# A change to a kernel

A Trainium2 kernel in raw Bass for eight cores. Each change is traced through the code before it is run; then its result is given, and at the end why.

## The inputs

From the reference program:

~~~python
D_MODEL = 1024
BATCH = 4
SEQ = 4096
DEPTH = 2
FOURIER_GROUPS = 4
FOURIER_GROUP_DIM = D_MODEL // 8
FOURIER_WIDTH = FOURIER_GROUPS * FOURIER_GROUP_DIM
DIFF_HEADS = 4
DIFF_QK_DIM = D_MODEL // 16
DIFF_V_DIM = 2 * DIFF_QK_DIM
DIFF_WIDTH = DIFF_HEADS * DIFF_V_DIM
DIFF_QK_WIDTH = DIFF_HEADS * 2 * DIFF_QK_DIM
EVEN_IN_WIDTH = FOURIER_WIDTH + 2 * DIFF_QK_WIDTH + DIFF_WIDTH
EVEN_MIX_WIDTH = FOURIER_WIDTH + DIFF_WIDTH
Q_BLOCK = 128
REL_BUCKETS = 32
REL_MAX_DIST = 128
SGU_CHUNK = 128
SGU_GROUPS = 8
SGU_WIDTH = D_MODEL
SGU_GROUP_DIM = SGU_WIDTH // SGU_GROUPS
D_FF = ((-(-8 * D_MODEL // 3) + 255) // 256) * 256
RMS_EPS = 1e-6
N_EVEN = (DEPTH + 1) // 2
N_ODD = DEPTH // 2
kernel_name = 'hybrid_fourier_diffattn_sgu_encoder'
def setup_inputs(seed: int = 0) -> dict:
    key = jax.random.key(seed)
    ks = jax.random.split(key, 20)
    f32 = jnp.float32
    nrm = lambda k, shape, scale: jax.random.normal(k, shape, f32) * scale
    gain = lambda k, shape: 1.0 + 0.02 * jax.random.normal(k, shape, f32)
    return {
        'x': jax.random.normal(ks[0], (BATCH, SEQ, D_MODEL), f32),
        'rel_bias_table': nrm(ks[1], (REL_BUCKETS, DIFF_HEADS), 0.5),
        'norm_mix_g': gain(ks[2], (DEPTH, D_MODEL)),
        'norm_ffn_g': gain(ks[3], (DEPTH, D_MODEL)),
        'even_w_in': nrm(ks[4], (N_EVEN, D_MODEL, EVEN_IN_WIDTH), D_MODEL ** -0.5),
        'even_w_out': nrm(ks[5], (N_EVEN, EVEN_MIX_WIDTH, D_MODEL), EVEN_MIX_WIDTH ** -0.5),
        'diff_lambda': nrm(ks[6], (N_EVEN, 4, DIFF_QK_DIM), 0.1),
        'diff_subln_g': gain(ks[7], (N_EVEN, DIFF_V_DIM)),
        'odd_w_uv': nrm(ks[8], (N_ODD, D_MODEL, 2 * SGU_WIDTH), D_MODEL ** -0.5),
        'odd_v_norm_g': gain(ks[9], (N_ODD, SGU_WIDTH)),
        'odd_w_s': nrm(ks[10], (N_ODD, SGU_GROUPS, SGU_CHUNK, SGU_CHUNK), SGU_CHUNK ** -0.5),
        'odd_b_s': gain(ks[11], (N_ODD, SGU_GROUPS, SGU_CHUNK)),
        'odd_w_out': nrm(ks[12], (N_ODD, SGU_WIDTH, D_MODEL), SGU_WIDTH ** -0.5),
        'ffn_w1': nrm(ks[13], (DEPTH, D_MODEL, D_FF), D_MODEL ** -0.5),
        'ffn_w3': nrm(ks[14], (DEPTH, D_MODEL, D_FF), D_MODEL ** -0.5),
        'ffn_w2': nrm(ks[15], (DEPTH, D_FF, D_MODEL), D_FF ** -0.5),
        'final_norm_g': gain(ks[16], (D_MODEL,)),
    }
~~~

## The kernel

This version passes the check below. Parts that the changes do not touch are left out, as marked.

~~~python
import math
import numpy as np
import ml_dtypes
from contextlib import ExitStack
import concourse.bass as bass
import concourse.mybir as mybir
from concourse.bass_utils import run_bass_kernel_spmd
F32 = mybir.dt.float32
BF16 = mybir.dt.bfloat16
I32 = mybir.dt.int32
AF = mybir.ActivationFunctionType
ALU = mybir.AluOpType
D = 1024
S = 4096
NB = 4
DFF = 2816
NJ = DFF // 128
NP = NJ // 2
EPS = 1e-6
LAM_INIT0 = 0.8 - 0.6 * math.exp(-0.3 * 0)
class Count:
# ... lines 22 to 26 left out
    def up(self, *key):
        self.n += 1
        self.book[(self.name,) + key] = self.n
        return self.sem, 1
    def up16(self, *key):
        self.n += 16
        self.book[(self.name,) + key] = self.n
        return self.sem, 16
    def has(self, *key):
        return (self.name,) + key in self.book
    def at(self, *key):
        if self.book["counted"]:
            return self.sem, self.book[(self.name,) + key]
        return self.sem, self.book.get((self.name,) + key, 1)
    def now(self):
        return self.sem, self.n
# ... lines 43 to 46 left out
    def wait_ge(self, sem, n):
        if self.height.get(id(sem), 0) < n:
            self.height[id(sem)] = n
            self.eng.wait_ge(sem, n)
class Banks:
# ... lines 52 to 61 left out
    def take_two(self, *key):
        self.n += self.n % 2
        b, old0 = self.take(*key)
        _, old1 = self.take(*key)
# ... lines 66 to 71 left out
OSL = (slice(0, 2048, 4), slice(2, 2048, 4), slice(1, 1024, 2), slice(1025, 2048, 2))
# ... lines 73 to 76 left out
            1: [(3 + i, 9 + 4 * i) for i in range(6)],
            2: [(7 + i, 9 + 4 * i) for i in range(6)],
            3: [(16, 5), (11, 9), (12, 13), (13, 17), (14, 21), (31, 25), (15, 29)]}
# ... lines 80 to 86 stand in the diff
    return 16 * (t // 2) + PAIRS[g][t % 2]
def key_order(qc):
    near_at = {p: kt for kt, p in NEAR_POS[qc]}
# ... lines 90 to 110 left out
def side_plan():
    queue = []
    for c in range(4):
        queue += [("dft", c, fi) for fi in range(4)] + ([("skip", 1)] if c < 3 else [])
# ... lines 115 to 117 left out
    count = {"dft": 8, "q2": 8, "k2": 8, "v2": 16, "k3": 8, "q3": 8, "op0": 4, "op1": 4, "at": 4, "nt": 8}
# ... lines 119 to 124 left out
    rows = []
# ... lines 126 to 158 left out
    return rows, [("at", 3, 3)] + queue + [("op1", t, p) for t in range(12, 16) for p in range(3)]
# ... lines 160 to 165 left out
def build_pass(nc, book):
    def din(name, shape, dt=F32):
        return nc.dram_tensor(name, list(shape), dt, kind="ExternalInput").ap()
    x = din("x", [S, D])
    w_in_d = din("w_in", [D, 2048])
    w_out0_d = din("w_out0", [D, D])
    w_uv_d = din("w_uv", [D, 2048])
    w_out1_d = din("w_out1", [D, D])
    w1_d = [din("w1_%d" % l, [D, DFF]) for l in range(2)]
    w3_d = [din("w3_%d" % l, [D, DFF]) for l in range(2)]
    w2_d = [din("w2_%d" % l, [DFF, D]) for l in range(2)]
# ... lines 177 to 181 left out
    dft_d = din("dft", [4, 2, 1024, 512], BF16)
    cheb_d = din("cheb", [128, 128], BF16)
    jrev_d = din("jrev", [128, 128], BF16)
    wown_d = din("wown", [128, 4, 1152])
    woth_d = din("woth", [128, 4, 3, 512])
# ... lines 187 to 192 stand in the diff
    es = ExitStack()
    with es:
        arena = es.enter_context(nc.sbuf_tensor("arena", [128, 431 * 256], BF16))
        psum = es.enter_context(nc.psum_tensor("psum", [128, 4096], F32))
        def count(name):
            return Count(nc, es, name, book)
        def view(off_kib, shape, dt):
            esz = 2 if dt == BF16 else 4
            n = 1
            for s_ in shape[1:]:
                n *= s_
            o = int(off_kib * 512)
            a = arena[:, o:o + n * esz // 2]
            if dt == F32:
                a = a.bitcast(F32)
            if len(shape) == 3:
                a = a.rearrange("p (a b) -> p a b", a=shape[1])
            elif len(shape) == 4:
                a = a.rearrange("p (a b c) -> p a b c", a=shape[1], b=shape[2])
            return a
# ... lines 213 to 223 left out
        wside_in = {nm: count("w%s_in" % nm) for nm in ("k2", "q2", "k3", "q3", "v23", "oa")}
        wfs_in = [count("wfs%d_in" % i) for i in range(4)]
        eb_in = count("eb_in")
# ... lines 227 to 232 stand in the diff
        wuv_in = [count("wuv%d_in" % cb) for cb in range(4)]
        wo1_in = count("wo1_in")
        gate_in = [count("wsT_in"), count("bsb_in"), count("gvT_in")]
# ... lines 236 to 245 left out
        grp = count("matmul_group")
        ev_act = count("bank_emptied_act")
        ev_dve = count("bank_emptied_dve")
        lam_exp = count("lam_exp")
        logits = count("logits")
# ... lines 251 to 257 left out
        side = count("side_item")
# ... lines 259 to 262 left out
        gate_sum = count("gate_sum")
        gate_mul = count("gate_mul")
        snap = count("partial_copied")
# ... lines 266 to 272 stand in the diff
                return None
            if key[0] in ("Y0", "Y1", "Z0", "Z1"):
                return block_sum.at("11" if key[0][0] == "Y" else "12", int(key[0][1]), *key[1:])
            if key[0] == "W1":
                return gated.at("21", *key[1:])
            return ev_act.at(*key) if ev_act.has(*key) else ev_dve.at(*key)
# ... lines 279 to 324 left out
        wv23 = view(189, [128, 8, 256], BF16)
# ... lines 326 to 328 left out
        w_oa = view(72, [128, 4, 1024], BF16)
# ... lines 330 to 339 left out
        hn2 = [view(o_, [128, 1024], BF16) for o_ in (108, 110)]
        hnT_ = view(84, [128, 8, 1024], BF16)
        T1, T2, T4 = (view(o_, [128, 4, 512], BF16) for o_ in (100, 104, 108))
        B11, B12 = hnT_[:, 0:4, 0:512], hnT_[:, 0:4, 512:1024]
        B21, B22 = hnT_[:, 4:8, 0:512], hnT_[:, 4:8, 512:1024]
# ... lines 345 to 353 stand in the diff
        w_uv = {0: view(179, [128, 8, 512], BF16), 2: view(133, [128, 8, 512], BF16), 3: view(189, [128, 8, 512], BF16)}
        w_o1 = [view(64 + 2 * kk, [128, 1024], BF16) for kk in range(8)]
        uT = view(112, [128, 8, 1024], BF16)
        yT = view(147, [128, 8, 1024], BF16)
        vn = [view(163 + 2 * i, [128, 1024], BF16) for i in range(8)]
        wsTf = view(141, [128, 8, 128], F32)
        wsr = [view(o_, [128, 8, 128], BF16) for o_ in (145, 211)]
        bsb = view(80, [128, 8, 128], F32)
        svt = view(207, [128, 8, 128], F32)
        gfin = view(141, [128, 1024], F32)
        ot = [view(o_, [128, 1024], F32) for o_ in (133, 137, 189, 193)]
        oh = [view(207 + 2 * i, [128, 512], F32) for i in range(2)]
        Lq = [psum[:, 0:1024], psum[:, 1024:2048]]
        own4 = hnT.rearrange("p k (f t c) -> p k f t c", f=2, t=16)
        banks = Banks(book)
        def raw_of(a):
            return (a - 8) % 3 if a >= 8 else (2 if a == 1 else 3)
# ... lines 371 to 374 left out
        def tensor():
# ... lines 376 to 378 left out
            def enter(*key):
                b, old = banks.take(*key)
                if old is not None and old[0] != "warm":
                    pe.wait_ge(*emptied(old))
                return b
            def warm_up(n):
# ... lines 385 to 388 left out
                for _ in range(n):
                    mm(bank(b, 256), lhsT=ident, rhs=warm, start=True, stop=True)
            def turn(n):
                b = enter("tr", n)
                pe.wait_ge(*normed.at("in", n))
                for kk in range(8):
                    i = nc.tensor.transpose(out=bank_bf(b)[:, kk * 128:(kk + 1) * 128], in_=hn[n % 3][:, kk * 128:(kk + 1) * 128], identity=ident)
# ... lines 396 to 447 left out
            def fold(a):
# ... lines 449 to 562 left out
            def side_work(item, lo, hi, n, b):
# ... lines 564 to 587 left out
                for m in range(lo, hi):
# ... lines 589 to 601 left out
                    elif kind == "v2":
                        t, kk = m // 8, m % 8
# ... lines 604 to 645 left out
            def free_bank(*key):
                b, old = banks.take(*key)
                if old is not None:
# ... lines 649 to 652 left out
                    else:
                        pe.wait_ge(*emptied(old))
                return b
            def turn_nt(st, t):
                b = free_bank("nt", st, t)
                pe.wait_ge(*normed.at("nt", st, t))
                for kk in range(8):
                    i = nc.tensor.transpose(out=bank_bf(b)[:, kk * 128:(kk + 1) * 128], in_=nt_slot(st, t)[:, kk * 128:(kk + 1) * 128], identity=ident)
                i.then_inc(*grp.up("nt", st, t))
            def up(l, blk):
                st = 4 * l + blk
                tail = list(SIDE_TAIL) if st == 0 else []
                for p in range(NP):
                    sl = (blk * NP + p) % 2
                    W, Y, Z = [0, 0], [0, 0], [0, 0]
                    def product(name, w, b, first, left, right):
                        for kk in range(4):
                            i = mm(bank(b), lhsT=left[:, kk, :], rhs=right[:, kk, :], start=(first and kk == 0), stop=(kk == 3), skip_group_check=True)
                        i.then_inc(*grp.up(name, w, l, blk, p))
                    for w in range(2):
                        W[w] = free_bank("W%d" % w, l, blk, p)
                        pe.wait_ge(*w13_in[sl][w].at(l, blk * NP + p))
# ... lines 675 to 703 stand in the diff
            def down(l, blk):
                st = NT_AFTER.get((l, blk))
                for g in range(16):
# ... lines 707 to 711 left out
                    for j in range(NJ):
                        if g == 0 and j == 0:
                            pe.wait_ge(*gated.at("12", l, blk, NP - 2))
                        if g in (0, 4) and j == 20:
                            pe.wait_ge(*gated.at("21" if g == 0 else "12", l, blk, NP - 1))
                        i = mm(bank(b), lhsT=GT[j][:, t * 128:(t + 1) * 128], rhs=W2h[half][j], start=(j == 0), stop=(j == NJ - 1))
# ... lines 718 to 720 left out
            def gate_v(blk, t):
                for half in range(2):
                    b = free_bank("gv", blk, t, half)
                    pe.wait_ge(*wuv_in[2 + half].at())
                    pe.wait_ge(*emptied(("nt", 2 + blk, t)))
                    for kk in range(8):
                        i = mm(bank(b), lhsT=hnT_[:, kk, t * 128:(t + 1) * 128], rhs=w_uvk[2 + half][kk], start=(kk == 0), stop=(kk == 7))
                    i.then_inc(*grp.up("gv", blk, t, half))
            def gate_u(blk, c):
                for tc in range(2):
                    b = free_bank("gu", blk, c, tc)
                    pe.wait_ge(*wuv_in[c // 4].at())
# ... lines 733 to 915 left out
                    square(hres[:, tile, :], 4 + st % 2, i).then_inc(*sq.up("nt", st, i))
            def take_nt(st, t):
                take(("nt", st, t), hnT_[:, :, t * 128:(t + 1) * 128], bank_bf(banks.of("nt", st, t)).rearrange("p (a b) -> p a b", a=8))
            def up(l, blk):
                nst = 4 * l + 1 if blk == 0 else 2 if l == 0 else None
                for p in range(NP):
                    at = (l, blk, p)
                    before = (l, blk, p - 1) if p else (l, blk - 1, NP - 1) if blk else (l - 1, 1, NP - 1) if l else None
                    def copy_part(i, w, name):
                        act.wait_ge(*grp.at(name, w, *at))
                        if before is not None:
                            act.wait_ge(*gated.at(("11", "12", "22")[i - 1], *before))
                        nc.scalar.copy(out=part[w][i - 1], in_=bank(banks.of("W%d" % w, *at))).then_inc(*snap.up(str(i), w, *at))
                    def silu_part(i, block):
                        act.wait_ge(*block_sum.at(block, 0, *at))
                        nc.scalar.activation(out=part[0][i - 1], in_=part[0][i - 1], func=AF.Silu).then_inc(*silu_set.up(block, *at))
                    copy_part(1, 0, "P1")
                    copy_part(1, 1, "P1")
                    silu_part(1, "11")
                    copy_part(2, 0, "P6")
                    copy_part(2, 1, "P6")
                    copy_part(3, 0, "P7")
                    silu_part(3, "22")
                    copy_part(3, 1, "P7")
                    act.wait_ge(*grp.at("P4", 0, *at))
                    if before is not None:
                        act.wait_ge(*gated.at("21", *before))
                    nc.scalar.activation(out=sil21, in_=bank(banks.of("W0", *at)), func=AF.Silu).then_inc(*ev_act.up("W0", *at))
                    silu_part(2, "12")
                    if nst is not None and p >= NP - 4:
                        i = 2 * (p - NP + 4)
                        squares_nt(nst, (i, i + 1))
# ... lines 948 to 1003 left out
        def vector():
            dve = Queue(nc.vector)
            V = nc.vector
            def newton(st, n, inv_d, *key):
                SS, X, Y, T = (a[:, 0:n] for a in stat_set(st))
# ... lines 1009 to 1068 left out
            def fold(a):
# ... lines 1070 to 1076 left out
                V.tensor_tensor(out=Zf[:, 8 + a, 264:516], in0=lo[:, 260:512], in1=bk[:, 260:512], op=ALU.add).then_inc(*ev_dve.up("fold", a))
# ... lines 1078 to 1171 left out
            V.tensor_tensor(out=Zf[0:1, 0, 0:260], in0=rowz[0:1], in1=rowb[0:1, 0:260], op=ALU.add).then_inc(*row_set.up("add"))
# ... lines 1173 to 1213 left out
            def epilogue(it):
# ... lines 1215 to 1234 left out
                for qt in range(4):
                    O0 = Osb[:, qt * 129:qt * 129 + 128]
                    dve.wait_ge(*vch.now())
                    V.scalar_tensor_tensor(out=junkD, in0=O0, scalar=1.0, in1=O0, op0=ALU.mult, op1=ALU.mult, accum_out=stat_set(st)[0][:, qt:qt + 1]).then_inc(*vch.up())
                    yield
                dve.wait_ge(*vch.now())
                yield from newton(st, 4, 1.0 / 128, "o_rstd", it)
                dve.wait_ge(*vch.at("gsub"))
                if it >= 1:
                    dve.wait_ge(*side.at("at", *ITERS[it - 1]))
# ... lines 1245 to 1249 left out
            def steps(gen, n):
                for _ in range(n):
                    next(gen, None)
            def wf_piece(fi, half):
                hs_ = slice(half * 512, (half + 1) * 512)
                for i in range(2):
                    dve.wait_ge(*wfs_in[2 * (fi % 2) + i].at(fi))
                dve.wait_ge(*side.at("v2", 15))
                V.tensor_tensor(out=w_of[:, fi, hs_], in0=wfs[2 * (fi % 2)][:, hs_], in1=wfs[2 * (fi % 2) + 1][:, hs_], op=(ALU.add if fi < 2 else ALU.subtract)).then_inc(*wf_sum.up(fi, half))
            def apply_nt(st, t):
                dve.wait_ge(*gain_in.at("nt", st))
                dve.wait_ge(*vch.at("nt_rstd", st))
                if st == 0 and t >= 1:
                    dve.wait_ge(*side.at("nt", t - 1))
                elif t >= 2:
                    dve.wait_ge(*grp.at("nt", st, t - 2))
# ... lines 1266 to 1283 stand in the diff
                for G in (2 * c, 2 * c + 1):
                    if 268 <= G <= 308 and (G - 268) % 12 in (0, 4):
                        wf_piece((G - 268) // 12, (G - 268) % 12 // 4)
                    if 436 <= G <= 450 and G % 2 == 0:
                        i_ = (G - 436) // 2
                        dve.wait_ge(*ev_dve.at("op1", i_, 2))
                        if i_:
                            dve.wait_ge(*vch.at("nt_sq", i_ - 1))
                        V.scalar_tensor_tensor(out=junk, in0=hres[:, i_, :], scalar=1.0, in1=hres[:, i_, :], op0=ALU.mult, op1=ALU.mult, accum_out=stat_set(4)[0][:, i_:i_ + 1]).then_inc(*vch.up("nt_sq", i_))
                    if G == 452:
# ... lines 1294 to 1301 stand in the diff
                for row in SIDE_AT.get(c, ()):
                    if row[4] == row[5]:
                        take_side(row[2], 7)
                        if row[2] == ("k2", 7):
                            V.memset(Vp[1][:, :, :, 128:129], 1.0).then_inc(*const_set.up("ones1"))
                    if row[2] == ("dft", 0, 3) and row[3] == 4:
                        dve.wait_ge(*side.at("dft", 0, 2))
                        V.tensor_tensor(out=Zf[0:1, 0, 0:260], in0=rowz[0:1], in1=rowb[0:1, 0:260], op=ALU.subtract).then_inc(*row_set.up("sub"))
                if c % 16 == 15:
                    steps(epi, 1000)
                    copy_o(c // 16)
# ... lines 1313 to 1322 stand in the diff
            def take_nt(st, t):
                take(("nt", st, t), hnT_[:, :, t * 128:(t + 1) * 128], bank_bf(banks.of("nt", st, t)).rearrange("p (a b) -> p a b", a=8))
            def add_res(key, tile, half):
# ... lines 1326 to 1345 stand in the diff
                        inst = V.tensor_tensor(out=part[w][i - 1], in0=bank(banks.of("%s%d" % (bank_name, w), *at)), in1=part[w][i - 1], op=ALU.add)
                        inst.then_inc(*block_sum.up(name, w, *at))
                    def gate_block(name, i, jj, tc):
# ... lines 1349 to 1371 stand in the diff
            def down(l, blk):
                st = NT_AFTER.get((l, blk))
# ... lines 1374 to 1384 left out
            def gate_s(blk, t):
                apply_nt(3 + blk, t)
                dve.wait_ge(*ev_act.at("gs", blk, t))
                dve.wait_ge(*gate_in[1].at())
                V.tensor_tensor(out=yT[:, :, t * 128:(t + 1) * 128], in0=svt, in1=bsb, op=ALU.add).then_inc(*gate_sum.up(blk, t))
            def gate_m(blk, t):
                dve.wait_ge(*gate_sum.at(blk, t))
                dve.wait_ge(*ev_act.at("gu", blk, 7, t // 4))
                V.tensor_tensor(out=yT[:, :, t * 128:(t + 1) * 128], in0=yT[:, :, t * 128:(t + 1) * 128], in1=uT[:, :, t * 128:(t + 1) * 128], op=ALU.mult).then_inc(*gate_mul.up(blk, t))
            def gate(blk):
                root_nt(3 + blk)
                for i in range(2):
                    dve.wait_ge(*sq.at("gv", blk, 4 * i + 3))
# ... lines 1398 to 1401 left out
                for t in range(1, 8):
# ... lines 1403 to 1405 left out
                    if t >= 2:
                        for half in range(2):
# ... lines 1408 to 1432 stand in the diff
                all_steps(newton(tile % 2, 1, 1.0 / D, "fin", tile))
                dve.wait_ge(*gfin_in.at())
# ... lines 1435 to 1437 left out
                V.scalar_tensor_tensor(out=ot[tile % 4], in0=hres[:, tile, :], scalar=stat_set(tile % 2)[2][:, 0:1], in1=gfin, op0=ALU.mult, op1=ALU.mult).then_inc(*normed.up("out", tile))
            SS, X, Y, T = stat_set(2)
            for half in range(2):
                hs_ = slice(half * 512, (half + 1) * 512)
# ... lines 1442 to 1447 left out
                dve.wait_ge(*ev_dve.now())
                V.scalar_tensor_tensor(out=junk[:, hs_], in0=hres[:, 15, hs_], scalar=1.0, in1=hres[:, 15, hs_], op0=ALU.mult, op1=ALU.mult, accum_out=SS[:, half:half + 1]).then_inc(*vch.up())
                dve.wait_ge(*vch.now())
                if half == 0:
                    V.tensor_scalar(out=X[:, 1:2], in0=SS[:, 0:1], scalar1=1.0 / D, scalar2=EPS, op0=ALU.mult, op1=ALU.add).then_inc(*vch.up())
            X1, Xh, Y, T = X[:, 0:1], X[:, 2:3], Y[:, 0:1], T[:, 0:1]
            V.scalar_tensor_tensor(out=X1, in0=SS[:, 1:2], scalar=1.0 / D, in1=X[:, 1:2], op0=ALU.mult, op1=ALU.add).then_inc(*vch.up())
            dve.wait_ge(*vch.now())
            V.tensor_scalar(out=Y.bitcast(I32), in0=X1.bitcast(I32), scalar1=1, scalar2=None, op0=ALU.arith_shift_right).then_inc(*vch.up())
            dve.wait_ge(*vch.now())
            V.tensor_scalar(out=Y.bitcast(I32), in0=Y.bitcast(I32), scalar1=-1.0, scalar2=float(0x5f3759df), op0=ALU.mult, op1=ALU.add).then_inc(*vch.up())
            V.tensor_scalar(out=Xh, in0=X1, scalar1=-0.5, scalar2=None, op0=ALU.mult).then_inc(*vch.up())
            for _ in range(3):
                dve.wait_ge(*vch.now())
                V.scalar_tensor_tensor(out=T, in0=Y, scalar=Xh, in1=Y, op0=ALU.mult, op1=ALU.mult).then_inc(*vch.up())
                dve.wait_ge(*vch.now())
                V.scalar_tensor_tensor(out=Y, in0=T, scalar=1.5, in1=Y, op0=ALU.add, op1=ALU.mult).then_inc(*vch.up())
            dve.wait_ge(*vch.now())
            for half in range(2):
                hs_ = slice(half * 512, (half + 1) * 512)
                V.scalar_tensor_tensor(out=oh[half], in0=hres[:, 15, hs_], scalar=Y, in1=gfin[:, hs_], op0=ALU.mult, op1=ALU.mult).then_inc(*normed.up("half", half))
        def gpsimd():
            pool = Queue(nc.gpsimd)
            rows = lambda d: d.rearrange("(k p) c -> p k c", p=128)
# ... lines 1472 to 1475 left out
            nc.gpsimd.dma_start(out=wk_s, in_=rows(w_in_d[:, 1024:1280])).then_inc(*wqkv_in["k"].up16())
            pool.wait_ge(*xin[1][1].at(1))
            nc.gpsimd.dma_start(out=wv_s, in_=rows(w_in_d[:, 1536:1792])).then_inc(*wqkv_in["v"].up16())
            nc.gpsimd.dma_start(out=wq_s, in_=rows(w_in_d[:, 512:768])).then_inc(*wqkv_in["q"].up16())
# ... lines 1480 to 1483 left out
            nc.gpsimd.dma_start(out=wk2, in_=rows(w_in_d[:, 1280:1408])).then_inc(*wside_in["k2"].up16())
            nc.gpsimd.dma_start(out=wq2, in_=rows(w_in_d[:, 768:896])).then_inc(*wside_in["q2"].up16())
# ... lines 1486 to 1510 stand in the diff
            pool.wait_ge(*grp.at("d", 0, 1, 7, 1))
            nc.gpsimd.dma_start(out=w_uv[0], in_=rows(w_uv_d[:, 0:512])).then_inc(*wuv_in[0].up16())
            for kk in range(8):
                nc.gpsimd.dma_start(out=w_uvk[1][kk], in_=w_uv_d[kk * 128:(kk + 1) * 128, 512:1024]).then_inc(*wuv_in[1].up16())
# ... lines 1515 to 1529 stand in the diff
            def load_x(g):
                for t in range(4):
                    if g >= 2:
                        sp.wait_ge(*normed.at("in", 4 * (g - 2) + t))
                    dma(out=xt[g % 2][:, t, :], in_=xv[:, tile_of(4 * g + t), :]).then_inc(*xin[g % 2][t].up16(g))
            def load_gain(st):
                dma(out=(gvF if st else gv0), in_=gvecs_d[1 + st // 2:2 + st // 2, :].partition_broadcast(128)).then_inc(*gain_in.up16("nt", st))
            def load_w2a(l):
                for o_, j0, j1 in W2A_PIECES:
                    dma(out=view(o_, [128, j1 - j0, 512], BF16), in_=w2s_d[l][0, :, j0:j1, :]).then_inc(*w2a_in.up16(l))
            def load_w2b(l, blk):
                for o_, j0, j1 in W2B_PIECES:
                    dma(out=view(o_, [128, j1 - j0, 512], BF16), in_=w2s_d[l][1, :, j0:j1, :]).then_inc(*w2b_in.up16(l, blk))
            load_x(0)
            dma(out=gvec, in_=gvecs_d[0:1, :].partition_broadcast(128)).then_inc(*gain_in.up16("x"))
            load_x(1)
            dma(out=cheb, in_=cheb_d).then_inc(*fconst_in[0].up16())
            dma(out=jrev, in_=jrev_d).then_inc(*fconst_in[1].up16())
# ... lines 1548 to 1551 left out
            dma(out=lam_sb, in_=lam_d.partition_broadcast(128)).then_inc(*lam_in[0].up16())
            dma(out=gsub, in_=subg_d.partition_broadcast(128)).then_inc(*lam_in[1].up16())
            dma(out=bconst, in_=bconst_d).then_inc(*lam_in[2].up16())
            load_x(6)
            load_x(7)
            def load_tab(c, w):
                dma(out=tabs[w], in_=dft_d[c, w].rearrange("(a p) n -> p a n", p=128)).then_inc(*tab_in[w].up16(c))
            def load_eb(G):
                dma(out=EB, in_=wown_d[:, ITERS[G // 32][0], :]).then_inc(*eb_in.up16(G))
            def load_ebo(G):
                dma(out=EBo, in_=woth_d[:, ITERS[G // 32][0], bias_of(G)[1], :]).then_inc(*ebo_in.up16(G))
# ... lines 1563 to 1575 left out
            for c in range(256):
                for G in (2 * c, 2 * c + 1):
                    if G + 1 in HEAD_STARTS:
                        sp.wait_ge(*prob_dve.at(near_run_end(G + 1)))
                        load_eb(G + 1)
                    for i, use in enumerate(EBO_USES[1:]):
                        if G == EBO_USES[i] + 2:
                            sp.wait_ge(*prob_dve.at(EBO_USES[i]))
                            load_ebo(use)
                    if G == 258:
                        sp.wait_ge(*logits.at(255))
                        sp.wait_ge(*value.at(255))
                        load_wf(0)
                        load_wf(1)
                    if G in (274, 286):
                        fi = 2 + (G - 274) // 12
                        sp.wait_ge(*wf_sum.at(fi - 2, 1))
                        load_wf(fi)
                    for t in range(4, 16):
                        if G == 316 + 3 * (t - 3):
                            dma(out=hres[:, t, :], in_=xv[:, t, :]).then_inc(*res_in[t].up16())
                    if G == 316:
                        sp.wait_ge(*side.at("q3", 3))
                        for t in range(4):
                            dma(out=hres[:, t, :], in_=xv[:, t, :]).then_inc(*res_in[t].up16())
                    if G == 434:
                        sp.wait_ge(*wf_sum.at(3, 1))
                        load_gain(0)
                for d in range(3):
                    if c == SIDE_START[("dft", d, 3)]:
                        sp.wait_ge(*side.at("dft", d, 2))
                        load_tab(d + 1, 0)
# ... lines 1608 to 1622 stand in the diff
            with nc.allow_non_contiguous_dma(reason="tiny transposed gain vector"):
                dma(out=gvT, in_=gvecs_d[5:6, :].rearrange("o (g c) -> (o c) g", g=8)).then_inc(*gate_in[2].up16())
            sp.wait_ge(*normed.at("nt", 2, 7))
# ... lines 1626 to 1643 stand in the diff
            sp.wait_ge(*normed.at("half", 0))
            dma(out=out_d[15 * 128:16 * 128, 0:512], in_=oh[0]).then_inc(*out_st[4].up16())
            for tile in range(11, 15):
                sp.wait_ge(*out_st[tile % 4].at(tile))
            sp.wait_ge(*out_st[4].at())
            sp.wait_ge(*out_st[5].at())
        RES_DONE = {1: lambda tile: ev_dve.at("op1", tile, 2), 2: lambda tile: ev_dve.at("d", 0, 0, tile, 1), 3: lambda tile: ev_dve.at("d", 0, 1, tile - 8, 1),
                    4: lambda tile: ev_dve.at("o", 0, tile, 1), 5: lambda tile: ev_dve.at("o", 1, tile - 8, 1)}
# ... lines 1652 to 1672 left out
def _const_tables(hf):
    j = np.arange(1024, dtype=np.int64)
    dft = np.zeros((4, 2, 1024, 512))
    for c, sl in enumerate((slice(0, 2048, 4), slice(2, 2048, 4), slice(1, 1024, 2), slice(1025, 2048, 2))):
# ... lines 1677 to 1679 left out
        dft[c, 0] = sgn * np.cos(ang) / 64.0
        dft[c, 1] = sgn * np.sin(ang) / 64.0
# ... lines 1682 to 1694 left out
    return dict(dft=bf(dft), cheb=bf(cheb), jrev=bf(jrev))
# ... lines 1696 to 1771 left out
~~~

## The check

Each version is built for the chip and then run in the instruction-level simulator with its race detector on. The run must end, and the outputs must be finite and agree with the reference within bounds. A version can fail by a data race, a semaphore race, a deadlock, NaN or inf, wrong values, a read of memory that it has not written, or a refusal by the build. The simulator fills memory that was never written with NaN and refuses most reads of bytes that still belong to an earlier tile.

## Change 1, to the kernel above

~~~diff
--- before.py
+++ after.py
@@ -80,7 +80,8 @@
 PIECES = ((0, 384), (384, 384), (768, 256))
 GT_OFF = [64, 66, 68, 70, 80, 82] + [112 + 2 * j for j in range(10)] + [72, 74, 76, 78, 179, 181]
 W2A_PIECES = ((149, 0, 16), (183, 16, 22))
-W2B_PIECES = ((165, 0, 14), (147, 14, 16), (197, 16, 18), (213, 18, 20), (132, 20, 21), (199, 21, 22))
+W2B_PIECES = ((165, 0, 14), (147, 14, 16), (196, 16, 20), (132, 20, 21), (214, 21, 22))
+WV23_AT, WOA_AT = 9, 28
 NT_AFTER = {(0, 0): 1, (0, 1): 2, (1, 0): 5}
 def tile_of(n):
     g, t = n // 4, n % 4
@@ -187,6 +188,7 @@
     bconst_d = din("bconst", [128, 12])
     wsT_d = din("wsT", [128, 8, 128])
     bs_d = din("bs", [1, 1024])
+    wcs_d = [nc.dram_tensor("wcs_%d" % l, [NP, 2, 128, 7, 512], BF16).ap() for l in range(2)]
     w2s_d = [nc.dram_tensor("w2s_%d" % l, [2, 128, NJ, 512], BF16).ap() for l in range(2)]
     out_d = nc.dram_tensor("out", [2048, D], F32, kind="ExternalOutput").ap()
     xv = x.rearrange("(n p) d -> p n d", p=128)
@@ -227,6 +229,10 @@
         ebo_in = count("ebo_in")
         res_in = [count("res%d_in" % t) for t in range(16)]
         w13_in = [[count("w%d_in%d" % (w, sl)) for w in (1, 3)] for sl in range(2)]
+        wraw_in = [count("wraw_in%d" % i) for i in range(2)]
+        wsum_made = count("wsum_made")
+        wraw_out = [count("wraw_out%d" % i) for i in range(2)]
+        wsum_out = count("wsum_out")
         w2_cast = [count("w2_cast%d" % l) for l in range(2)]
         w2a_in = count("w2a_in")
         w2b_in = count("w2b_in")
@@ -266,7 +272,6 @@
         block_sum = count("block_sum")
         silu_set = count("silu_set")
         gated = count("gated")
-        w_sum = count("weight_sum")
         t_sum = count("token_sum")
         def emptied(key):
             if key[0] == "warm":
@@ -345,9 +350,11 @@
         T3 = B12
         GT = [view(o_, [128, 1024], BF16) for o_ in GT_OFF]
         W2h = [[view(o_ + j - j0, [128, 512], BF16) for o_, j0, j1 in pieces for j in range(j0, j1)] for pieces in (W2A_PIECES, W2B_PIECES)]
-        w13 = [view(o_, [128, 2, 8, 256], BF16) for o_ in (133, 189)]
-        wsum = [view(o_, [128, 3, 2, 512], BF16).rearrange("p s w (k c) -> p s w k c", k=4) for o_ in (141, 207)]
-        part = [[view(165 + 2 * i, [128, 512], F32) for i in range(3)], [view(o_, [128, 512], F32) for o_ in (173, 175, 213)]]
+        w7 = [[view(o_, [128, 7, 4, 128], BF16) for o_ in os_] for os_ in ((133, 140), (189, 207))]
+        A11_, A12_, S3_, A22_, S1_, S2_, S4_ = range(7)
+        wraw = [view(o_, [128, 8, 256], BF16) for o_ in (207.5, 211.5)]
+        wsums = view(197, [128, 3, 4, 128], BF16)
+        part = [[view(165 + 2 * i, [128, 512], F32) for i in range(3)], [view(o_, [128, 512], F32) for o_ in (173, 175, 197)]]
         sil21 = view(171, [128, 512], F32)
         w_uv1_off = (128, 129, 130, 131, 187, 188, 197, 198)
         w_uvk = [[view(o_ + kk, [128, 512], BF16) for kk in range(8)] for o_ in (179,)] + [[view(o_, [128, 512], BF16) for o_ in w_uv1_off]] + [[view(o_ + kk, [128, 512], BF16) for kk in range(8)] for o_ in (133, 189)]
@@ -675,29 +682,26 @@
                         if p == 0 and w == 0:
                             for t in range(4):
                                 pe.wait_ge(*emptied(("nt", st, t) if st else ("nt", t)))
-                        product("P1", w, W[w], True, w13[sl][:, w, 0:4, 0:128], B11)
+                        product("P1", w, W[w], True, w7[sl][w][:, A11_], B11)
                         Y[w] = free_bank("Y%d" % w, l, blk, p)
-                        product("P2", w, Y[w], True, w13[sl][:, w, 4:8, 0:128], B21)
+                        product("P2", w, Y[w], True, w7[sl][w][:, A12_], B21)
                     for w in range(2):
                         pe.wait_ge(*snap.at("1", w, l, blk, p))
-                        pe.wait_ge(*w_sum.at("S2", l, blk * NP + p))
                         pe.wait_ge(*t_sum.at(2, st))
-                        product("P6", w, W[w], False, wsum[sl][:, 1, w], T2)
+                        product("P6", w, W[w], False, w7[sl][w][:, S2_], T2)
                     for w in range(2):
                         Z[w] = free_bank("Z%d" % w, l, blk, p)
-                        product("P5", w, Z[w], True, wsum[sl][:, 0, w], T1)
+                        product("P5", w, Z[w], True, w7[sl][w][:, S1_], T1)
                         pe.wait_ge(*snap.at("2", w, l, blk, p))
-                        pe.wait_ge(*w_sum.at("S3", l, blk * NP + p))
                         pe.wait_ge(*t_sum.at(3, st))
-                        product("P7", w, W[w], False, w13[sl][:, w, 0:4, 128:256], T3)
+                        product("P7", w, W[w], False, w7[sl][w][:, S3_], T3)
                     for w in range(2):
                         pe.wait_ge(*snap.at("3", w, l, blk, p))
                         pe.wait_ge(*t_sum.at(4, st))
-                        product("P4", w, W[w], False, w13[sl][:, w, 4:8, 128:256], T4)
+                        product("P4", w, W[w], False, w7[sl][w][:, A22_], T4)
                         pe.wait_ge(*block_sum.at("22", w, l, blk, p))
-                        pe.wait_ge(*w_sum.at("S4", l, blk * NP + p))
-                        product("P3", w, Z[w], False, wsum[sl][:, 2, w], B22)
-                    for _ in range(3 if p >= 3 else 0):
+                        product("P3", w, Z[w], False, w7[sl][w][:, S4_], B22)
+                    for _ in range(3 if p >= 5 else 0):
                         if tail:
                             item = tail.pop(0)
                             side_work(item, 0, 4, 4, free_bank(*item))
@@ -1266,18 +1270,6 @@
                 elif st > 1:
                     dve.wait_ge(*grp.at("nt", st - 1, 7))
                 V.scalar_tensor_tensor(out=nt_slot(st, t), in0=hres[:, nt_tile(st, t), :], scalar=stat_set(4 + st % 2)[2][:, t:t + 1], in1=(gvF if st else gv0), op0=ALU.mult, op1=ALU.mult).then_inc(*normed.up("nt", st, t))
-            def weight_sums(l, p):
-                raw_, s_ = w13[p % 2], wsum[p % 2]
-                A11, A21 = raw_[:, :, 0:4, 0:128], raw_[:, :, 0:4, 128:256]
-                A12, A22 = raw_[:, :, 4:8, 0:128], raw_[:, :, 4:8, 128:256]
-                for w in range(2):
-                    dve.wait_ge(*w13_in[p % 2][w].at(l, p))
-                V.tensor_tensor(out=s_[:, 0], in0=A21, in1=A22, op=ALU.add).then_inc(*w_sum.up("S1", l, p))
-                dve.wait_ge(*w_sum.now())
-                V.tensor_tensor(out=s_[:, 1], in0=s_[:, 0], in1=A11, op=ALU.subtract).then_inc(*w_sum.up("S2", l, p))
-                V.tensor_tensor(out=A21, in0=A11, in1=A21, op=ALU.subtract).then_inc(*w_sum.up("S3", l, p))
-                dve.wait_ge(*w_sum.at("S2", l, p))
-                V.tensor_tensor(out=s_[:, 2], in0=A12, in1=s_[:, 1], op=ALU.subtract).then_inc(*w_sum.up("S4", l, p))
             epi = iter(())
             root = iter(())
             for c in range(256):
@@ -1294,8 +1286,6 @@
                         dve.wait_ge(*vch.at("nt_sq", 7))
                         root = newton(4, 8, 1.0 / D, "nt_rstd", 0)
                     if 462 <= G <= 504 and (G - 462) % 6 == 0:
-                        if G == 462:
-                            steps(epi, 12)
                         apply_nt(0, (G - 462) // 6)
                     if biased(G):
                         bias_mul(G)
@@ -1313,10 +1303,9 @@
                     epi = epilogue(c // 16)
                 if 226 <= c < 230:
                     steps(root, 3)
+                    steps(epi, 1)
                 else:
-                    steps(epi, 3)
-                if c == 251:
-                    weight_sums(0, 0)
+                    steps(epi, 5 if 230 <= c < 237 else 3)
             def root_nt(st):
                 dve.wait_ge(*sq.at("nt", st, 7))
                 all_steps(newton(4 + st % 2, 8, 1.0 / D, "nt_rstd", st))
@@ -1326,20 +1315,21 @@
                 hs_ = slice(half * 512, (half + 1) * 512)
                 dve.wait_ge(*grp.at(*key))
                 V.tensor_tensor(out=hres[:, tile, hs_], in0=bank(banks.of(*key)), in1=hres[:, tile, hs_], op=ALU.add).then_inc(*ev_dve.up(*key))
-            def token_sums(st):
-                for t in range(8):
-                    dve.wait_ge(*emptied(("nt", st, t) if st else ("nt", t)))
-                V.tensor_tensor(out=T1, in0=B12, in1=B11, op=ALU.subtract).then_inc(*t_sum.up(1, st))
-                dve.wait_ge(*t_sum.now())
-                V.tensor_tensor(out=T2, in0=B22, in1=T1, op=ALU.subtract).then_inc(*t_sum.up(2, st))
-                V.tensor_tensor(out=T3, in0=B22, in1=B12, op=ALU.subtract).then_inc(*t_sum.up(3, st))
-                dve.wait_ge(*t_sum.at(2, st))
-                V.tensor_tensor(out=T4, in0=B21, in1=T2, op=ALU.subtract).then_inc(*t_sum.up(4, st))
+            def token_sums(st, first):
+                if first:
+                    for t in range(8):
+                        dve.wait_ge(*emptied(("nt", st, t) if st else ("nt", t)))
+                    V.tensor_tensor(out=T1, in0=B12, in1=B11, op=ALU.subtract).then_inc(*t_sum.up(1, st))
+                    dve.wait_ge(*t_sum.now())
+                    V.tensor_tensor(out=T2, in0=B22, in1=T1, op=ALU.subtract).then_inc(*t_sum.up(2, st))
+                else:
+                    V.tensor_tensor(out=T3, in0=B22, in1=B12, op=ALU.subtract).then_inc(*t_sum.up(3, st))
+                    dve.wait_ge(*t_sum.at(2, st))
+                    V.tensor_tensor(out=T4, in0=B21, in1=T2, op=ALU.subtract).then_inc(*t_sum.up(4, st))
             def up(l, blk):
                 tail = list(SIDE_TAIL) if l == 0 and blk == 0 else []
                 for p in range(NP):
                     at = (l, blk, p)
-                    q = blk * NP + p
                     def block(name, w, i, bank_name, group):
                         dve.wait_ge(*snap.at(str(i), w, *at))
                         dve.wait_ge(*grp.at(group, w, *at))
@@ -1349,23 +1339,27 @@
                         dve.wait_ge(*silu_set.at(name, *at))
                         dve.wait_ge(*block_sum.at(name, 1, *at))
                         V.tensor_tensor(out=GT[2 * p + jj][:, tc * 512:(tc + 1) * 512], in0=part[1][i - 1], in1=part[0][i - 1], op=ALU.mult).then_inc(*gated.up(name, *at))
+                    if p == 0:
+                        token_sums(4 * l + blk, True)
                     block("11", 0, 1, "Y", "P2")
                     block("11", 1, 1, "Y", "P2")
+                    if p == 0:
+                        token_sums(4 * l + blk, False)
                     gate_block("11", 1, 0, 0)
+                    if l == 0 and blk == 0 and p < 5:
+                        steps(epi, 3)
                     block("22", 0, 3, "Z", "P5")
                     block("22", 1, 3, "Z", "P5")
                     gate_block("22", 3, 1, 1)
-                    if q + 1 < 2 * NP:
-                        weight_sums(l, q + 1)
+                    if l == 0 and blk == 0 and p < 5:
+                        steps(epi, 3 if p < 4 else 100)
                     block("12", 0, 2, "Z", "P3")
                     dve.wait_ge(*grp.at("P4", 1, *at))
                     dve.wait_ge(*ev_act.at("W0", *at))
                     V.tensor_tensor(out=GT[2 * p + 1][:, 0:512], in0=bank(banks.of("W1", *at)), in1=sil21, op=ALU.mult).then_inc(*gated.up("21", *at))
                     block("12", 1, 2, "Z", "P3")
                     gate_block("12", 2, 0, 1)
-                    if l == 0 and blk == 0 and p < 3:
-                        steps(epi, 14)
-                    for _ in range(3 if p >= 3 else 0):
+                    for _ in range(3 if p >= 5 else 0):
                         if tail:
                             item = tail.pop(0)
                             take_side(item, banks.of(*item))
@@ -1408,25 +1402,18 @@
                             add_res(("o", blk, t - 2, half), 8 * blk + t - 2, half)
                     if (t - 1) % 2:
                         take_nt(3 + blk, t - 1)
-                if blk == 1:
-                    dve.wait_ge(*grp.at("gs", 1, 7))
-                    weight_sums(1, 0)
                 for t in (6, 7):
                     for half in range(2):
                         add_res(("o", blk, t, half), 8 * blk + t, half)
                 take_nt(3 + blk, 7)
-            token_sums(0)
             up(0, 0)
             down(0, 0)
-            token_sums(1)
             up(0, 1)
             down(0, 1)
             gate(0)
             gate(1)
-            token_sums(4)
             up(1, 0)
             down(1, 0)
-            token_sums(5)
             up(1, 1)
             def finish(tile):
                 dve.wait_ge(*sq.at("fin", tile))
@@ -1486,25 +1473,46 @@
             pool.wait_ge(*normed.at("in", 31))
             nc.gpsimd.dma_start(out=wk3, in_=rows(w_in_d[:, 1408:1536])).then_inc(*wside_in["k3"].up16())
             nc.gpsimd.dma_start(out=wq3, in_=rows(w_in_d[:, 896:1024])).then_inc(*wside_in["q3"].up16())
-            pool.wait_ge(*side.at("dft", 3, 3))
-            nc.gpsimd.dma_start(out=wv23, in_=rows(w_in_d[:, 1792:2048])).then_inc(*wside_in["v23"].up16())
-            pool.wait_ge(*logits.at(255))
-            nc.gpsimd.dma_start(out=w_oa, in_=rows(w_out0_d[512:1024, :])).then_inc(*wside_in["oa"].up16())
-            for l in range(2):
-                for j in range(NJ):
-                    nc.gpsimd.dma_start(out=w2s_d[l][:, :, j, :].rearrange("h p c -> p h c"), in_=w2_d[l][j * 128:(j + 1) * 128, :].rearrange("p (h c) -> p h c", h=2)).then_inc(*w2_cast[l].up16())
-            def load_w13(l, p):
-                cs = slice((p % NP) * 256, (p % NP + 1) * 256)
-                nc.gpsimd.dma_start(out=w13[p % 2][:, 0, :, :], in_=rows(w1_d[l][:, cs])).then_inc(*w13_in[p % 2][0].up16(l, p))
-                nc.gpsimd.dma_start(out=w13[p % 2][:, 1, :, :], in_=rows(w3_d[l][:, cs])).then_inc(*w13_in[p % 2][1].up16(l, p))
-            def ffn_loads(l):
-                for p in range(2, 2 * NP):
-                    pool.wait_ge(*grp.at("P3", 1, l, (p - 2) // NP, (p - 2) % NP))
-                    load_w13(l, p)
-            pool.wait_ge(*side.at("op0", 15, 2))
-            load_w13(0, 0)
-            load_w13(0, 1)
-            ffn_loads(0)
+            pool.wait_ge(*ev_dve.at("fold", 1))
+            def raw_load(u):
+                b, l, p = u % 2, u // (2 * NP), u // 2 % NP
+                if u >= 2:
+                    pool.wait_ge(*wraw_out[b].at(u - 2))
+                nc.gpsimd.dma_start(out=wraw[b], in_=rows((w1_d, w3_d)[u % 2][l][:, p * 256:(p + 1) * 256])).then_inc(*wraw_in[b].up16(u))
+            def raw_sums(u):
+                b, l, p, w = u % 2, u // (2 * NP), u // 2 % NP, u % 2
+                A11, A21 = wraw[b][:, 0:4, 0:128], wraw[b][:, 0:4, 128:256]
+                A12, A22 = wraw[b][:, 4:8, 0:128], wraw[b][:, 4:8, 128:256]
+                S1, S2, S4 = wsums[:, 0], wsums[:, 1], wsums[:, 2]
+                pool.wait_ge(*wraw_in[b].at(u))
+                if u >= 1:
+                    pool.wait_ge(*wsum_out.at(u - 1))
+                nc.gpsimd.tensor_tensor(out=S1, in0=A21, in1=A22, op=ALU.add).then_inc(*wsum_made.up("S1", u))
+                pool.wait_ge(*wsum_made.at("S1", u))
+                nc.gpsimd.tensor_tensor(out=S2, in0=S1, in1=A11, op=ALU.subtract).then_inc(*wsum_made.up("S2", u))
+                nc.gpsimd.tensor_tensor(out=A21, in0=A11, in1=A21, op=ALU.subtract).then_inc(*wsum_made.up("S3", u))
+                pool.wait_ge(*wsum_made.at("S2", u))
+                nc.gpsimd.tensor_tensor(out=S4, in0=A12, in1=S2, op=ALU.subtract).then_inc(*wsum_made.up("S4", u))
+                place = wcs_d[l][p, w].rearrange("q s (k c) -> q (s k) c", k=4)
+                nc.gpsimd.dma_start(out=place[:, 0:8, :], in_=wraw[b][:, :, 0:128]).then_inc(*wraw_out[b].up16(u))
+                pool.wait_ge(*wsum_made.at("S3", u))
+                nc.gpsimd.dma_start(out=place[:, 8:16, :], in_=wraw[b][:, :, 128:256]).then_inc(*wraw_out[b].up16(u))
+                pool.wait_ge(*wsum_made.at("S4", u))
+                nc.gpsimd.dma_start(out=place[:, 16:28, :], in_=wsums.rearrange("q s k c -> q (s k) c")).then_inc(*wsum_out.up16(u))
+            def w2_to_bf16(l, j):
+                nc.gpsimd.dma_start(out=w2s_d[l][:, :, j, :].rearrange("h p c -> p h c"), in_=w2_d[l][j * 128:(j + 1) * 128, :].rearrange("p (h c) -> p h c", h=2)).then_inc(*w2_cast[l].up16())
+            raw_load(0)
+            for u in range(4 * NP):
+                if u + 1 < 4 * NP:
+                    raw_load(u + 1)
+                raw_sums(u)
+                w2_to_bf16(u // NJ, u % NJ)
+                if u == WV23_AT:
+                    pool.wait_ge(*side.at("dft", 3, 3))
+                    nc.gpsimd.dma_start(out=wv23, in_=rows(w_in_d[:, 1792:2048])).then_inc(*wside_in["v23"].up16())
+                if u == WOA_AT:
+                    pool.wait_ge(*logits.at(255))
+                    nc.gpsimd.dma_start(out=w_oa, in_=rows(w_out0_d[512:1024, :])).then_inc(*wside_in["oa"].up16())
             pool.wait_ge(*grp.at("P3", 1, 0, 1, NP - 1))
             nc.gpsimd.dma_start(out=w_uv[2], in_=rows(w_uv_d[:, 1024:1536])).then_inc(*wuv_in[2].up16())
             nc.gpsimd.dma_start(out=w_uv[3], in_=rows(w_uv_d[:, 1536:2048])).then_inc(*wuv_in[3].up16())
@@ -1515,15 +1523,10 @@
             for kk in range(8):
                 nc.gpsimd.dma_start(out=w_o1[kk], in_=w_out1_d[kk * 128:(kk + 1) * 128, :]).then_inc(*wo1_in.up16())
             for blk in range(2):
-                if blk == 1:
-                    pool.wait_ge(*grp.at("gv", 1, 7, 1))
-                    load_w13(1, 0)
-                    load_w13(1, 1)
                 pool.wait_ge(*gate_in[0].at())
                 for t in range(2):
                     pool.wait_ge(*vch.at("gv_rstd", blk, 0))
                     nc.gpsimd.tensor_scalar(out=wsr[t], in0=wsTf, scalar1=stat_set(2)[2][:, t:t + 1], scalar2=1.0, op0=ALU.mult, op1=ALU.mult).then_inc(*ws_pool.up(blk, t))
-            ffn_loads(1)
         def sync():
             sp = Queue(nc.sync)
             dma = nc.sync.dma_start
@@ -1608,15 +1611,34 @@
                     if c == SIDE_START[("dft", d, 3)] + 2:
                         sp.wait_ge(*side.at("dft", d, 3))
                         load_tab(d + 1, 1)
+            def load_w7(l, q, ws=(0, 1)):
+                for w in ws:
+                    dma(out=w7[q % 2][w].rearrange("q s k c -> q (s k c)"), in_=wcs_d[l][q % NP, w].rearrange("q s c -> q (s c)")).then_inc(*w13_in[q % 2][w].up16(l, q))
+            def up_loads(l, blk):
+                for p in range(2, NP):
+                    sp.wait_ge(*grp.at("P3", 1, l, blk, p - 2))
+                    load_w7(l, blk * NP + p)
+            def down_loads(l, blk):
+                sp.wait_ge(*gated.at("12", l, blk, NP - 1))
+                load_w2b(l, blk)
+                if blk == 0:
+                    load_w7(l, NP)
+                    load_w7(l, NP + 1)
+            sp.wait_ge(*side.at("op0", 15, 2))
+            for u in (4 * NP - 2, 4 * NP - 1):
+                sp.wait_ge(*wraw_out[u % 2].at(u))
+                sp.wait_ge(*wsum_out.at(u))
+            load_w7(0, 0)
+            load_w7(0, 1)
             for blk in range(2):
+                up_loads(0, blk)
                 if blk == 0:
                     sp.wait_ge(*w2_cast[0].at())
                     sp.wait_ge(*side.at("op1", 15, 2))
                     load_w2a(0)
                 sp.wait_ge(*grp.at("P3", 1, 0, blk, NP - 1))
                 load_gain(1 + blk)
-                sp.wait_ge(*gated.at("12", 0, blk, NP - 1))
-                load_w2b(0, blk)
+                down_loads(0, blk)
             sp.wait_ge(*grp.at("d", 0, 1, 7, 1))
             dma(out=wsTf, in_=wsT_d).then_inc(*gate_in[0].up16())
             dma(out=bsb.rearrange("p g c -> p (g c)"), in_=bs_d.partition_broadcast(128)).then_inc(*gate_in[1].up16())
@@ -1626,18 +1648,24 @@
             load_gain(3)
             sp.wait_ge(*normed.at("nt", 3, 7))
             load_gain(4)
+            sp.wait_ge(*grp.at("gv", 1, 7, 1))
+            load_w7(1, 0, (0,))
+            sp.wait_ge(*grp.at("gs", 1, 7))
+            sp.wait_ge(*gate_sum.at(1, 7))
+            load_w7(1, 0, (1,))
+            load_w7(1, 1)
             for blk in range(2):
                 if blk == 0:
                     sp.wait_ge(*w2_cast[1].at())
                     sp.wait_ge(*grp.at("o", 1, 7, 1))
                     load_w2a(1)
+                up_loads(1, blk)
                 sp.wait_ge(*grp.at("P3", 1, 1, blk, NP - 1))
                 if blk == 0:
                     load_gain(5)
                 else:
                     dma(out=gfin, in_=gvecs_d[4:5, :].partition_broadcast(128)).then_inc(*gfin_in.up16())
-                sp.wait_ge(*gated.at("12", 1, blk, NP - 1))
-                load_w2b(1, blk)
+                down_loads(1, blk)
             for tile in range(15):
                 sp.wait_ge(*normed.at("out", tile))
                 dma(out=out_d[tile * 128:(tile + 1) * 128, :], in_=ot[tile % 4]).then_inc(*out_st[tile % 4].up16(tile))
~~~

### Trace

1. The hunks in diff order.
- `W2B_PIECES`: tiles 16..19 move to 196, tile 21 to 214; `WV23_AT, WOA_AT` are added.
- `wcs_d`: new DRAM scratch, two of [11, 2, 128, 7, 512] BF16.
- Semaphores `wraw_in`, `wsum_made`, `wraw_out`, `wsum_out` are added; `w_sum` goes.
- Views: `w7`, `wraw`, `wsums` replace `w13`, `wsum`; `part[1][2]` moves from 213 to 197.
- PE `up`: products read `w7`; `w_sum` waits go; the tail starts at p >= 5.
- DVE: `weight_sums` goes; `token_sums` is split into two halves inside `up`; epilogue steps are redistributed.
- Pool: `raw_load`, `raw_sums`, `w2_to_bf16` loop over 44 units; `load_w13` and `ffn_loads` go.
- SP: `load_w7`, `up_loads`, `down_loads`.

2. Extents in KiB. `w7` blocks are 7*4*128*2 = 7168 bytes: 133-140, 140-147, 189-196, 207-214. `wraw` is 8*256*2 = 4 KiB: 207.5-211.5 and 211.5-215.5. The arena is 431*256*2 = 220672 bytes = 215.5 KiB, so the last one ends exactly at the limit. `wsums` is 3 KiB: 197-200. `part[1][2]` is 2 KiB: 197-199. `W2B_PIECES` are 165-179, 147-149, 196-200, 132-133, 214-215, and cover j 0..21 with none missing. `w7[1][0]` ends at 196 and `w7[1][1]` at 214, so W2B touches neither.

3. Do the seven scratch slots carry the right blocks? `place[:, 0:8, :]` takes `wraw[b][:, :, 0:128]`: k 0..3 is A11, 4..7 is A12. Rows 8:16 take columns 128:256: A21, replaced by S3, and then A22. Rows 16:28 take S1, S2, S4. That is the order of `A11_, A12_, S3_, A22_, S1_, S2_, S4_ = range(7)`. The PE pairs are the old ones: P1 A11, P2 A12, P6 S2, P5 S1, P7 S3, P4 A22, P3 S4. Shapes are [128,8,128] or [128,12,128] on both sides. Closed.

4. Pool ordering. u=0: load 0, then load 1 without a wait, wait `wraw_in[0]` at 16, S1, wait, S2, S3, wait S2, S4. S3 overwrites A21 in place, which S1 read; S1 was waited for. S2 writes `wsums[:,1]` and S3 writes raw columns 128:256, so they are disjoint. The first out DMA reads columns 0:128 only, which S3 does not write. The second waits S3, the third S4. u=1 loads unit 2 after `wraw_out[0].at(0)` = 32, both DMAs, and writes S1 after `wsum_out.at(0)` = 16. Middle, u=20: `raw_load(21)` waits for unit 19 in buffer 1. Last, u=43: no further load. The arithmetic is SBUF to SBUF BF16 `tensor_tensor`, with no PSUM operand. Closed.

5. Is the scratch complete before it is read? SP waits `wraw_out[0].at(42)`, `wraw_out[1].at(43)` and `wsum_out.at(42)`, `wsum_out.at(43)`; the last of these on each semaphore is its full total. The Trainium skill's page on DMA says only the completion semaphore orders a dependent DMA, and these are such waits. They also precede `load_w7(0, 1)`, which overwrites `wraw` at 207.5. Closed.

6. `w7` reuse. `up_loads` loads p=2 after P3 w=1 of p=0, and p=10 after p=8; q and p-2 share a slot. Across blocks, q=11 uses slot 1 (last read at p=9) and q=12 slot 0 (p=10). `down_loads` runs after P3 of p=10. P3 w=1 is the last product of a pair, and matmuls complete in program order per the skill's TensorE page. Layer 1: `load_w7(1, 0, (0,))` at 133-140 waits for the last `gv`, the reader of `w_uv[2]`; the rest waits for the last `gs` and `gate_sum`, which free `wsr`, `wsTf` and `svt`. Closed.

7. Token sums: can the split deadlock? The first half needs only emptied transposes. PE issues P1 and P2, then waits t_sum 2, already made. The second half follows `block("11", 1, ...)`, which needs P2 and `snap` 1; P7 then waits t_sum 3. T3 overwrites B12 after T1 read it, because `dve.wait_ge(*t_sum.now())` intervenes. Nothing waits in a circle.

8. Early life of 197-200 and 207.5-215.5: Pool waits `ev_dve.at("fold", 1)` first. The views that lived there in the attention phase are left out, so this stays undecided.

9. `part[1][2]` at 197 against W2B at 196-200. `load_w2b` waits `gated.at("12", l, blk, NP - 1)`, and DVE issues the reading `gate_block("22", ...)` earlier; its gated increment comes earlier in the same count. The next ACT copy waits on P7 of the following `up`, which PE issues after `down`. Closed.

10. Who else names 196? `w_uv = {..., 3: view(189, [128, 8, 512], BF16)}` is 8*512*2 = 8192 bytes, hence 189-197. The new `(196, 16, 20)` puts `W2h[1][16]` at 196-197, the same KiB as `w_uv[3]` chunk kk=7. The old table began at 197 and did not meet it. Is there an order between the two?

11. Pool: `pool.wait_ge(*grp.at("P3", 1, 0, 1, NP - 1))`, then the DMAs into `w_uv[2]` and `w_uv[3]`. SP, after the same P3: `load_gain(2)`, then the wait `gated.at("12", 0, 1, NP - 1)`, then `load_w2b(0, 1)`. Neither queue waits for the other's completion: SP has no wait on `wuv_in[3]` here, and Pool has none on `w2b_in` or on the matmuls of `down(0, 1)`. Could the gated wait imply the Pool DMA? It comes from DVE after P3 and says nothing of Pool. Both DMAs write 196-197 with no edge between them.

12. The readers: `down(0, 1)` uses `W2h[half][j]` for half 1 and j=16, and `gate_v` uses `w_uvk[3][7]`. One copy destroys the other. Pool's wait for `grp.at("d", 0, 1, 7, 1)` comes only after the `w_uv[3]` DMA has been issued, so it does not help. The values are finite BF16 weights either way, so damage would be wrong numbers, but the unordered pair exists on every schedule.

13. Remaining: `w_uv[2]` at 133-141 meets `w7[0]`, whose last P3 is the wait just named; W2B tile 20 at 132-133 stops short. `w_uv1_off` 197 and 198 load after the last `d` matmul of block 1. Both close.

14. Weighing: the one certain fault is the 1 KiB overlap at 196 in layer 0, block 1, between SP's W2B load, its PE reads and Pool's `w_uv[3]` load. With the race detector on, the unordered accesses should be reported before the wrong values are compared. The hidden early tenants could only add another race. The forecast is a data race.

Verdict before the run: it fails with a data race (chance of passing: 4 in 100).

### Result

The version failed with a data race.

~~~text
RaceCondition: Single-core race (core 0)
READ(arena) without proper synchronization with prior op WRITE(arena) which is DVE instruction #1172, but this READ is only synchronized with DVE instructions through #1171.
Prior Instruction I-20227 : DVE TensorTensor out=[dt.bfloat16@arena_set+38400:[[110336, 128], [1, 512]]] in=[dt.float32@arena_set+50432:[[55168, 128], [1, 512]], dt.float32@arena_set+43264:[[55168, 128], [1, 512]]] op=AluOpType.mult  update:S[gated]++1
Current Instruction I-9106 :  PE Matmult out=[dt.float32@psum_set+2048:[[4096, 128], [1, 256]]] in=[dt.bfloat16@arena_set+38656:[[110336, 128], [1, 256]], dt.bfloat16@arena_set+80128:[[110336, 128], [1, 128]]] start_tensor_calc=False stop_tensor_calc=False tile_size=(128, 128) tile_position=(0, 0) 
~~~

## Trying a fix

DVE #1172 writes bf16 38400, 75 KiB: columns 512:1024 of GT[17], by `gate_block("22", 3, 1, 1)` at p=8. PE I-9106 reads 256 columns at 38656, 75.5 KiB: `w_oa` chunk 1, columns 768:1024, an op1 piece 2. PE had waited only for `block_sum`, #1171. The change starts the tail at p >= 5, so nine items finish by p=7. The old schedule finished before GT[16] at p=8, with at most 15. A repair of the count needs 15 by p=7: five per pair with the start kept at p = 5; starting before p = 4 would cross the epilogue, which ends at p=4. Step 11's 196 KiB race is real too: `w_uv[3]` must wait for the last `d`. The same slip recurs at `ot[3]`, 193-197, likely written during `down(1, 1)`; it goes to 207, `oh` to 193 and 211.

~~~diff
--- before.py
+++ after.py
@@ -369,6 +369,6 @@
         svt = view(207, [128, 8, 128], F32)
         gfin = view(141, [128, 1024], F32)
-        ot = [view(o_, [128, 1024], F32) for o_ in (133, 137, 189, 193)]
-        oh = [view(207 + 2 * i, [128, 512], F32) for i in range(2)]
+        ot = [view(o_, [128, 1024], F32) for o_ in (133, 137, 189, 207)]
+        oh = [view(o_, [128, 512], F32) for o_ in (193, 211)]
         Lq = [psum[:, 0:1024], psum[:, 1024:2048]]
         own4 = hnT.rearrange("p k (f t c) -> p k f t c", f=2, t=16)
@@ -702,5 +702,5 @@
                         pe.wait_ge(*block_sum.at("22", w, l, blk, p))
                         product("P3", w, Z[w], False, w7[sl][w][:, S4_], B22)
-                    for _ in range(3 if p >= 5 else 0):
+                    for _ in range(5 if p >= 5 else 0):
                         if tail:
                             item = tail.pop(0)
@@ -1360,5 +1360,5 @@
                     block("12", 1, 2, "Z", "P3")
                     gate_block("12", 2, 0, 1)
-                    for _ in range(3 if p >= 5 else 0):
+                    for _ in range(5 if p >= 5 else 0):
                         if tail:
                             item = tail.pop(0)
@@ -1516,6 +1516,6 @@
             pool.wait_ge(*grp.at("P3", 1, 0, 1, NP - 1))
             nc.gpsimd.dma_start(out=w_uv[2], in_=rows(w_uv_d[:, 1024:1536])).then_inc(*wuv_in[2].up16())
+            pool.wait_ge(*grp.at("d", 0, 1, 7, 1))
             nc.gpsimd.dma_start(out=w_uv[3], in_=rows(w_uv_d[:, 1536:2048])).then_inc(*wuv_in[3].up16())
-            pool.wait_ge(*grp.at("d", 0, 1, 7, 1))
             nc.gpsimd.dma_start(out=w_uv[0], in_=rows(w_uv_d[:, 0:512])).then_inc(*wuv_in[0].up16())
             for kk in range(8):
~~~

Five items at p=5, 6 and 7 end the `w_oa` reads before P2 of p=8, which the first GT[16] write awaits. PE and DVE pop equal counts, and the banks that the two extra items recycle are emptied by work of the same pair. `w_uv[3]` now follows every W2B read, and `ot[3]` leaves 196. The main risks are the left-out early tenants of `wraw` and `wsums`, the delayed epilogue's buffers, and a second race hidden by the first. Chance of passing: 66 in 100.

The patched version passed the check.

The run confirms that the race is gone and that nothing else is reported in the simulator; the patched version was not run on a chip. Five items per pair cure it and keep the later start at p = 5. "needs 15 by p=7" is an upper bound: the printed `return` gives 13 items plus whatever is left in `queue`, whose length is in left-out lines. Four per pair would end only 12 by p = 7; five end 15, as many as the old schedule. The `w_uv[3]` hunk gives up that load's overlap with `down(0, 1)`. The `ot`/`oh` hunk guesses at left-out lines. No run tested either alone.

## Why change 1 failed

The deciding rule comes from the offset table: `GT` tiles 16 to 19 lie on `w_oa`, so every item that reads `w_oa` has to precede the pair p = 8. Before the change only the count protected these bytes: three items per pair from p = 3. The `GT[16]` write waits for P2 of its own pair, which covers the reads that PE issued before that P2 and none after it; no wait placed at that write names the last reader of `w_oa`. Part of the damage is ordered and so silent to a race detector: the first `GT[16]` write of that pair precedes `block_sum` "22", which PE awaits. A chip would then use gate results as weights.

The second fault has its own rule: two DMA queues that each wait for the same event are not ordered against each other. `w_uv[3]` and the W2B load shared one KiB that way. The old table, starting at 197, kept them apart.

The trace in hindsight. The forecast had the right kind of failure, but by another cause than the one reported. No step followed "the tail starts at p >= 5", which step 1 had listed; counting the items left when p = 8 begins would have met the tiles on `w_oa`.

Step 14 is false in "the one certain fault is the 1 KiB overlap": the tail fault is equally certain and comes earlier, in block 0 of layer 0. The overlap in steps 10 to 12 recounts correctly (189 + 8 = 197 against 196), and no printed wait orders it. The earlier race stopped the check before it, and the patched version removes it together with the tail fault, so no run showed it alone.

Step 13 misnames the last reader of `w7[0]`: in block 1 slot 0 is last read at p = 9 (q = 20), while the wait at `NP - 1` is on a product of slot 1. That wait is later on PE, so the step's conclusion holds. Step 10 asks who else names 196 and misses `ot[3]`, which at 193-197 meets the same KiB; whether it is written while `down(1, 1)` reads there rests on left-out lines. Step 8 rests on left-out lines; the patched version's run raises no race there.

To carry over. When a change delays side work or lowers its rate, count the items left when the first new tile lands on the buffer that they still read, using the offset table and the loop bounds.
